# A change to a kernel

A Trainium2 kernel in Tile for eight cores. Each change is traced through the code before it is run; then its result is given, and at the end why.

## The inputs

From the reference program:

~~~python
D_MODEL = 1024
BATCH = 1
SEQ = 512
DEPTH = 1
N_MIXERS = 2
MEM_LEN = 256
D_FF = 2752
LN_EPS = 1e-5
ALPHA = (2 * DEPTH) ** 0.25
BETA_INIT = (8 * DEPTH) ** -0.25
GDN_HEADS = 6
GDN_DK = 128
GDN_DV = 128
GDN_W = GDN_HEADS * GDN_DV
GDN_CONV = 4
GDN_CHUNK = 64
DSA_HEADS = 12
DSA_DH = 64
DSA_W = DSA_HEADS * DSA_DH
DSA_KV_RANK = 256
IDX_HEADS = 8
IDX_DIM = 64
TOPK_MAX = 256
Q_BLOCK = 128
MEM_HEADS = 4
MEM_DH = 64
MEM_W = MEM_HEADS * MEM_DH
GDN_IN = 4 * GDN_W + 2 * GDN_HEADS + MEM_W
DSA_IN = DSA_W + DSA_KV_RANK + IDX_HEADS * IDX_DIM + IDX_DIM + IDX_HEADS + MEM_W
MIX_OUT = GDN_W + MEM_W
kernel_name = "hybrid_gdn_dsa_macaron_deepnorm"
~~~

The reference program's inputs, by name, type and shape, before any split over the cores:

~~~text
x: bfloat16 [1, 512, 1024]
mem: bfloat16 [1, 256, 1024]
l0_ffn1_w_in: bfloat16 [1024, 5504]
l0_ffn1_w_out: bfloat16 [2752, 1024]
l0_ln1_g: bfloat16 [1024]
l0_ln1_b: bfloat16 [1024]
l0_w_in: bfloat16 [1024, 3340]
l0_conv_w: bfloat16 [4, 2304]
l0_a_log: bfloat16 [6]
l0_dt_bias: bfloat16 [6]
l0_onorm_g: bfloat16 [128]
l0_w_mem_kv: bfloat16 [1024, 512]
l0_w_o: bfloat16 [1024, 1024]
l0_ln2_g: bfloat16 [1024]
l0_ln2_b: bfloat16 [1024]
l0_ffn2_w_in: bfloat16 [1024, 5504]
l0_ffn2_w_out: bfloat16 [2752, 1024]
l0_ln3_g: bfloat16 [1024]
l0_ln3_b: bfloat16 [1024]
l1_ffn1_w_in: bfloat16 [1024, 5504]
l1_ffn1_w_out: bfloat16 [2752, 1024]
l1_ln1_g: bfloat16 [1024]
l1_ln1_b: bfloat16 [1024]
l1_w_in: bfloat16 [1024, 1864]
l1_kv_norm_g: bfloat16 [256]
l1_w_uk: bfloat16 [12, 64, 256]
l1_w_uv: bfloat16 [12, 256, 64]
l1_kidx_ln_g: bfloat16 [64]
l1_kidx_ln_b: bfloat16 [64]
l1_w_mem_kv: bfloat16 [1024, 512]
l1_w_o: bfloat16 [1024, 1024]
l1_ln2_g: bfloat16 [1024]
l1_ln2_b: bfloat16 [1024]
l1_ffn2_w_in: bfloat16 [1024, 5504]
l1_ffn2_w_out: bfloat16 [2752, 1024]
l1_ln3_g: bfloat16 [1024]
l1_ln3_b: bfloat16 [1024]
~~~

## The kernel

This version passes the check below. Parts that the changes do not touch are left out, as marked.

~~~python
import numpy as np
import ml_dtypes
from concourse import mybir, bass
from concourse.libnrt import PhysicalAddress, get_dma_mask_from_physical, logical_to_physical_core_id
from concourse.kernels.custom_comms.operand import DstId, remote_transfer
ALPHA = 2.0 ** 0.25
G = [list(range(8))]
F32 = mybir.dt.float32
BF = mybir.dt.bfloat16
ACT = mybir.ActivationFunctionType
OP = mybir.AluOpType
AX = mybir.AxisListType
ET_ = mybir.EngineType
ALL = ("core_a", "core_b", "hbm")
FF = 344
KTS = [(0, 128), (128, 128), (256, 88)]
NLVL = 7
NENG = 8
KORD = [(b, h) for b in range(4) for h in range(2)]
def input_shard_spec():
    return {
        "l0_ffn1_w_out": (ALL, None),
        "l0_ffn2_w_out": (ALL, None),
    }
def _consts():
# ... lines 26 to 29 left out
    for lv in range(NLVL):
        b = 1 << lv
        j, i = p[:, None], p[None, :]
        lm.append(((j // (2 * b) == i // (2 * b)) & ((j // b) % 2 == 0) & ((i // b) % 2 == 1)).astype(np.float32))
    sel = np.zeros((128, 4, 64), np.float32)
    for c in range(4):
# ... lines 36 to 45 left out
    cf = np.concatenate([pm, pm4], axis=1).astype(np.float32)
    return cb, cf
def kernel(tc, ins, outs):
    nc = tc.nc
# ... lines 50 to 54 left out
    with tc.sbuf_pool(name="w", bufs=1) as wp, tc.sbuf_pool(name="s", bufs=1) as sp, \
            tc.psum_pool(name="pa", bufs=8) as pa, \
            tc.manual_schedule(engines={ET_.PE, ET_.Activation, ET_.DVE}):
        def A(shape=(128, 512), dt=F32, name="a"):
            return pa.tile(list(shape), dt, name=name, tag="a")
        def B(shape=(128, 512), dt=F32, name="b"):
            return pa.tile(list(shape), dt, name=name, tag="a")
        mm = nc.tensor.matmul
        nc.scalar.preload_act_table(ACT.Silu)
        wz = wp.tile([128, 512], BF, name="wz")
        nc.vector.memset(wz[:], 0.0)
        def warm(n):
            w = A(name="warm")
            for i in range(n):
                mm(w[:], lhsT=wz[:, 0:128], rhs=wz[:], start=True, stop=True)
        warm(7)
        cb = wp.tile([128, cb_np.shape[1]], BF, name="cb")
        nc.sync.dma_start(out=cb[:, 0:128], in_=cb_d[:, 0:128])
        x_d = ins["x"][0]
        xs = [sp.tile([128, 1024], BF, name=f"xs{c}", tag=f"xs{c}") for c in range(4)]
# ... lines 75 to 77 left out
        def load_wi(name, split):
            w = wp.tile([128, 8, 2 * FF], BF, name=name)
            src = ins[name].rearrange("(k p) f -> p k f", p=128)
            n = 8 // split
            for s in range(split):
                nc.sync.dma_start(out=w[:, s * n:(s + 1) * n, 0:FF], in_=src[:, s * n:(s + 1) * n, bass.ds(pid * FF, FF)])
                nc.sync.dma_start(out=w[:, s * n:(s + 1) * n, FF:2 * FF], in_=src[:, s * n:(s + 1) * n, bass.ds(pid * FF + 2752, FF)])
            return w
        def load_wo(name):
            w = wp.tile([128, 3, 1024], BF, name=name)
            nc.sync.dma_start(out=w[:, 0:2, :], in_=ins[name][0:256, :].rearrange("(k p) f -> p k f", p=128))
            nc.sync.dma_start(out=w[0:88, 2, :], in_=ins[name][256:344, :])
            return w
        wi1 = load_wi("l0_ffn1_w_in", 2)
        cw_s = sp.tile([12, 128], BF, name="cw_s")
# ... lines 93 to 96 left out
        cf = wp.tile([128, cf_np.shape[1]], F32, name="cf")
# ... lines 98 to 104 left out
        ro = so + 512
        nmask = cb[:, ro + 640:ro + 768]
        aI = [cb[:, ro + 128 + 256 * i:ro + 256 + 256 * i] for i in range(2)]
        aIw = [[cb[:, ro + 128 + 256 * i:ro + 384 + 256 * i], cb[:, ro + 256 * i:ro + 256 + 256 * i]] for i in range(2)]
        pmm, pm4 = [cf[:, 128 * i:128 * (i + 1)] for i in range(2)]
        onesb = wp.tile([128, 1], BF, name="onesb")
        nc.gpsimd.memset(onesb[:], 1.0)
        eps5 = wp.tile([128, 1], F32, name="eps5")
        nc.gpsimd.memset(eps5[:], 1e-5)
        phalf = wp.tile([128, 4], F32, name="phalf")
        nc.gpsimd.memset(phalf[:], 0.5)
        nmask0 = wp.tile([128, 128], BF, name="nmask0")
        nc.gpsimd.tensor_scalar(out=nmask0[:], in0=lmask[0], scalar1=30000.0, scalar2=-30000.0, op0=OP.mult, op1=OP.add)
        epsq = wp.tile([128, 1], F32, name="epsq")
        nc.gpsimd.memset(epsq[:], 1e-6 * 128e-5)
        xres = sp.tile([128, 512], BF, name="xres")
        for h in range(2):
            nc.sync.dma_start(out=xres[h * 64:(h + 1) * 64, :], in_=x_d[bass.ds(pid * 64, 64), h * 512:(h + 1) * 512])
        def load_ln(i, hold):
            g = wp.tile([128, 2, 256], BF, name=f"ln{i}")
            hold(g[:, :, 0:1])
            for j, nm in enumerate(("g", "b")):
                d = ins[f"l0_ln{i}_{nm}"]
                for q in range(4):
                    nc.sync.dma_start(out=g[q * 32:(q + 1) * 32, j, :], in_=d[q * 256:(q + 1) * 256].unsqueeze(0).to_broadcast([32, 256]))
            return g
        lnr_s = sp.tile([32, 128], BF, name="lnr_s")
        for i, nm in enumerate(("ln1_g", "ln1_b", "ln2_g", "ln2_b")):
            nc.sync.dma_start(out=lnr_s[i * 8:(i + 1) * 8, :], in_=ins["l0_" + nm].rearrange("(k p) -> k p", p=128))
        mem_s = sp.tile([128, 2, 1024], BF, name="mem_s")
        nc.sync.dma_start(out=mem_s[:], in_=ins["mem"][0].rearrange("(c p) d -> p c d", p=128))
        wkv = wp.tile([128, 8, 512], BF, name="wkv")
        nc.sync.dma_start(out=wkv[:], in_=ins["l0_w_mem_kv"].rearrange("(k p) f -> p k f", p=128))
        win = ins["l0_w_in"].rearrange("(k p) f -> p k f", p=128)
        wba = wp.tile([128, 8, 12], BF, name="wba")
        nc.sync.dma_start(out=wba[:], in_=win[:, :, 3072:3084])
        gp_b = sp.tile([128, 2, 6], BF, name="gp_b")
        nc.sync.dma_start(out=gp_b[:, 0, :], in_=ins["l0_a_log"][:].unsqueeze(0).to_broadcast([128, 6]))
        nc.sync.dma_start(out=gp_b[:, 1, :], in_=ins["l0_dt_bias"][:].unsqueeze(0).to_broadcast([128, 6]))
        wqm = wp.tile([128, 8, 256], BF, name="wqm")
        nc.sync.dma_start(out=wqm[:], in_=win[:, :, 3084:3340])
        wg = wp.tile([128, 4, 8, 128], BF, name="wg")
        def load_wg(m):
            nc.sync.dma_start(out=wg[:, m, :, :], in_=win[:, :, bass.ds(head * 128 + 768 * m, 128)])
        load_wg(1)
        ong_b = sp.tile([128, 1], BF, name="ong_b")
        nc.sync.dma_start(out=ong_b[:], in_=ins["l0_onorm_g"][:].unsqueeze(1))
        xT = sp.tile([128, 8, 512], BF, name="xT")
# ... lines 153 to 158 left out
        def pack_wi(wi, nm, k0, k1, cp):
            for o, c, n in ((0, 256, 64), (64, FF + 256, 64), (128, 320, 24), (160, FF + 320, 24)):
                cp(wrs[nm][:, k0:k1, o:o + n], wi[:, k0:k1, c:c + n])
        def wr_tile(nm):
            wrs[nm] = wp.tile([128, 8, 192], BF, name=f"wr{nm}", tag="wr")
            for o in (152, 184):
                nc.gpsimd.memset(wrs[nm][:, :, o:o + 8], 0.0)
# ... lines 166 to 169 left out
        def ffn_up(rhs, wi, nm):
            wr = wrs[nm]
            hT = sp.tile([128, 3, 512], BF, name=f"hT{nm}", tag="hT")
            ps = [[A(name="g"), A(name="u")] for _ in range(2)]
            pt, pa_mix = A((128, 256), name="gut"), A(name="gu")
            def full(m, j, i):
                k, r = rhs[i]
                mm(ps[m][j][:], lhsT=wi[:, k, j * FF + m * 128:j * FF + m * 128 + 128], rhs=r, start=(i == 0), stop=(i == 7))
            def mix(i):
                k, r = rhs[i]
                mm(pa_mix[:], lhsT=wr[:, k, 0:128], rhs=r, start=(i == 0), stop=(i == 7))
            def tail(i):
                k, r = rhs[i]
                n = r.shape[1] // 2
                for h in range(2):
                    mm(pt[h * 64:(h + 1) * 64, :], lhsT=wr[:, k, 128:192], rhs=r[:, h * n:(h + 1) * n], start=(i == 0), stop=(i == 7))
            def prod(o, g, u, sg):
                nc.scalar.activation(sg, g, ACT.Silu)
                nc.vector.tensor_tensor(out=o, in0=sg, in1=u, op=OP.mult)
# ... lines 189 to 195 left out
            sg = [sp.tile([128, 512], BF, name=f"sg{nm}{m}", tag=f"sg{m}") for m in range(3)]
# ... lines 197 to 203 left out
            sgt = sp.tile([128, 256], BF, name=f"sgt{nm}", tag="sgt")
# ... lines 205 to 209 left out
            for h in range(2):
                sl = slice(h * 256, (h + 1) * 256)
                prod(hT[0:64, 2, sl], pa_mix[0:64, sl], pa_mix[64:128, sl], sg[2][64:128, sl])
            return hT
        def down_pair(hT, wo, rhs, put, first, last):
            ys = [[A(name="y")] for _ in rhs]
# ... lines 216 to 231 left out
        def put2(dst, y, i):
            if len(y) == 2:
                nc.vector.tensor_copy(dst[:, 0:256], y[0][:])
                nc.scalar.copy(dst[:, 256:512], y[1][:])
            elif i == 0:
                nc.vector.tensor_copy(dst, y[0][:])
            else:
                nc.scalar.copy(dst, y[0][:])
        def scatter(cc, recv, send, i):
            return cc.remote_dma_broadcast_einops(recv.rearrange("p c f -> p (c f)"), send.rearrange("p c f -> p (c f)"),
                                                  remote_sem=cc.sems[i], rearrange="R (S t) f -> S (R t) f", sizes={"t": 16})
        sent = []
        def ffn_down(hT, wo, nm):
            ysend = [sp.tile([128, 4, 512], BF, name=f"ysend{nm}{j}", tag=f"ysend{j}") for j in range(2)]
            yrecv = [sp.tile([128, 4, 512], BF, name=f"yrecv{nm}{j}", tag=f"yrecv{j}") for j in range(2)]
            sent.extend(ysend)
            parts = [(0, 0, 4), (1, 0, 2), (1, 2, 4)]
            with tc.collective(replica_groups=G, shared_outs=[y[:] for y in yrecv], sems=3) as cc:
                incs = []
                def send():
                    j, a, b = parts[len(incs)]
                    incs.append(scatter(cc, yrecv[j][:, a:b], ysend[j][:, a:b], len(incs)))
                for j in range(2):
                    rr = lambda p, n, kt, j=j: wo[p:n, kt, :].rearrange("p (h j f) -> p h j f", h=2, j=2)[:, :, j, :]
# ... lines 256 to 259 left out
                for i, (j, a, b) in enumerate(parts):
                    cc.wait_inc(cc.sems[i], incs[i], acquire=[yrecv[j][:, a:b]])
            return yrecv
        def ffn_down_tok(hT, wo, nm):
            ysend = [sp.tile([128, 2, 1024], BF, name=f"ysend{nm}{p}", tag=f"ysend{p}") for p in range(2)]
            yrecv = [sp.tile([128, 2, 1024], BF, name=f"yrecv{nm}{p}", tag=f"yrecv{p}") for p in range(2)]
            parts = [(0, 0, 2), (1, 0, 1), (1, 1, 2)]
            with tc.collective(replica_groups=G, shared_outs=[y[:] for y in yrecv], sems=3) as cc:
                incs = []
                for t in range(4):
# ... lines 270 to 272 left out
                    if t > 0:
                        p, a, b = parts[len(incs)]
                        incs.append(scatter(cc, yrecv[p][:, a:b], ysend[p][:, a:b], len(incs)))
                for i, (p, a, b) in enumerate(parts):
                    cc.wait_inc(cc.sems[i], incs[i], acquire=[yrecv[p][:, a:b]])
            return yrecv
        def residual_tok(snd, p):
            z = A((128, 256), name=f"z{p}")
            for n, (i, b2) in enumerate([(i, b2) for i in range(2) for b2 in range(2)]):
                for q in range(4):
                    mm(z[q * 32:(q + 1) * 32, :], lhsT=snd[q % 2][:, b2, q // 2, p * 32:(p + 1) * 32], rhs=aIw[i][b2], start=(n == 0), stop=False)
            return z
        def sel_tok(z, yrecv, p):
            for c in range(2):
                for q in range(4):
                    mm(z[q * 32:(q + 1) * 32, :], lhsT=sel[c][:, 0:32], rhs=yrecv[p][:, c, q * 256:(q + 1) * 256], start=False, stop=(c == 1))
        def tok_stats(z, nm):
            return tok_rest(tok_bn(z, nm), nm)
        def tok_bn(z, nm):
            st = sp.tile([128, 6], F32, name=f"st{nm}")
            nc.vector.bn_stats(st[:], z[:])
            return st
        def tok_rest(st, nm):
            return tok_fin(tok_aggr(st, nm), nm)
        def tok_aggr(st, nm):
            mv = sp.tile([128, 2], F32, name=f"mv{nm}")
            nc.vector.bn_aggr(mv[:], st[:])
            return mv
        def tok_fin(mv, nm):
            nc.vector.scalar_tensor_tensor(out=mv[:, 1:2], in0=mv[:, 0:1], scalar=mv[:, 0:1], in1=mv[:, 1:2], op0=OP.mult, op1=OP.add)
            pst = B((128, 2), F32, "pst")
            mm(pst[:], lhsT=pm4, rhs=mv[:], start=True, stop=True)
            s = sp.tile([128, 4], F32, name=f"s{nm}")
            nc.vector.tensor_scalar(out=s[:, 1:2], in0=pst[:, 0:1], scalar1=pst[:, 0:1], scalar2=pst[:, 1:2], op0=OP.mult, op1=OP.subtract)
            nc.vector.tensor_copy(s[:, 0:1], pst[:, 0:1])
            nc.scalar.activation(s[:, 2:3], s[:, 1:2], ACT.Ln, scale=-1.0, bias=eps5[:])
            nc.scalar.activation(s[:, 3:4], s[:, 2:3], ACT.Exp, scale=-0.5)
            return s
        def residual_x():
            z = [A((128, 256), name=f"z{j}") for j in range(2)]
            for j in range(2):
                for i in range(2):
                    for h in range(2):
                        mm(z[j][h * 64:(h + 1) * 64, :], lhsT=aI[i][:, h * 64:(h + 1) * 64], rhs=xres[:, j * 256:(j + 1) * 256], start=(i == 0), stop=False)
            return z
        def residual_T(snd):
            z = [A((128, 256), name=f"z{j}") for j in range(2)]
            for j in range(2):
                for n, (i, b2) in enumerate([(i, b2) for i in range(2) for b2 in range(2)]):
                    for h in range(2):
                        mm(z[j][h * 64:(h + 1) * 64, :], lhsT=snd[j][:, b2, h, :], rhs=aIw[i][b2], start=(n == 0), stop=False)
            return z
        def sel_reduce(z, yrecv, j):
            for c in range(4):
                for h in range(2):
                    mm(z[j][h * 64:(h + 1) * 64, :], lhsT=sel[c], rhs=yrecv[j][:, c, h * 256:(h + 1) * 256], start=False, stop=(c == 3))
        def ln_stats(z, nm, between, after=None, pre=None):
            st = sp.tile([128, 2, 6], F32, name=f"st{nm}")
# ... lines 331 to 333 left out
            mv = sp.tile([128, 2], F32, name=f"mv{nm}")
# ... lines 335 to 341 left out
            s = sp.tile([128, 6], F32, name=f"s{nm}")
            nc.vector.tensor_tensor(out=s[:, 1:2], in0=mv[:, 0:1], in1=pst[:, 0:1], op=OP.subtract)
            nc.vector.scalar_tensor_tensor(out=s[:, 2:3], in0=s[:, 1:2], scalar=s[:, 1:2], in1=pst[:, 1:2], op0=OP.mult, op1=OP.add)
            nc.scalar.activation(s[:, 3:4], s[:, 2:3], ACT.Ln, bias=eps5[:])
            nc.scalar.activation(s[:, 4:5], s[:, 3:4], ACT.Exp, scale=-0.5)
            zc = sp.tile([128, 256], F32, name=f"zc{nm}", tag="zc")
            nc.vector.tensor_scalar(out=zc[:], in0=z[0][:], scalar1=pst[:, 0:1], scalar2=None, op0=OP.subtract)
            nc.vector.tensor_scalar(out=s[:, 0:1], in0=pst[:, 0:1], scalar1=-1.0, scalar2=None, op0=OP.mult)
            nc.scalar.mul(s[:, 5:6], s[:, 0:1], s[:, 4:5])
            return s, zc
        def ln_gather(z, szc, gT, nm, mid=None):
            s, zc = szc
            zn = sp.tile([128, 512], BF, name=f"zn{nm}", tag="zn")
            for b in range(2):
                sl = slice(b * 128, b * 128 + 128)
                nc.vector.tensor_scalar(out=zn[:, sl], in0=zc[:, sl], scalar1=s[:, 4:5], scalar2=None, op0=OP.mult)
            nc.scalar.activation(zn[:, 256:512], z[1][:], ACT.Identity, bias=s[:, 5:6], scale=s[:, 4:5])
            snd = [sp.tile([128, 2, 2, 64], BF, name=f"snd{nm}{i}") for i in range(2)]
            rcv = [sp.tile([128, 8, n], BF, name=f"rcv{nm}{i}", tag=f"rcv{i}") for i, n in enumerate((64, 64, 128, 128, 128))]
# ... lines 361 to 366 left out
            for b in range(4):
                k = b
                nc.vector.tensor_scalar(out=snd[b // 2][:, b % 2, 0, :], in0=tp[b][0][:, 0, :], scalar1=gT[:, 0, k:k + 1], scalar2=gT[:, 1, k:k + 1], op0=OP.mult, op1=OP.add)
                k = 4 + b
                nc.scalar.activation(snd[b // 2][:, b % 2, 1, :], tp[b][1][:, 0, :], ACT.Identity, bias=gT[:, 1, k:k + 1], scale=gT[:, 0, k:k + 1])
            return snd, rcv
        def gather(cc, rcv, snd):
            return [bcast(cc, i, rcv[i][:], snd[0][:, 0, i, :] if i < 2 else snd[(i - 1) // 2][:, (i - 1) % 2].rearrange("p h t -> p (h t)")) for i in range(5)]
        def piece(rcv, b, h):
            return rcv[b + 1][:, :, h * 64:(h + 1) * 64] if b else rcv[h][:, :, :]
        def bcast(cc, i, rcv, snd):
            return cc.remote_dma_broadcast_einops(rcv, snd, remote_sem=cc.sems[i], repeat="R p f -> S p R f")
        warm(1)
        hT1 = ffn_up([(k, xT[:, k, :]) for k in range(8)], wi1, 1)
        cwp = B((128, 12), BF, "cwp")
        nc.tensor.transpose(out=cwp[:], in_=cw_s[:], identity=idb[0:12, 0:12])
        cw = sp.tile([128, 12], F32, name="cw")
        nc.vector.tensor_copy(cw[:], cwp[:])
        diag = wp.tile([128, 12, 128], BF, name="diag")
        for i in range(12):
            nc.gpsimd.tensor_scalar(out=diag[:, i, :], in0=idb, scalar1=cw[:, i:i + 1], scalar2=None, op0=OP.mult)
        P1 = [{l: sp.tile([128, 2, 128], BF, name=f"P{g}_{l}") for l in range(1, NLVL)} for g in range(2)]
# ... lines 389 to 391 left out
        qz = sp.tile([128, 2, 128], BF, name="qz")
        nc.gpsimd.memset(qz[:], 0.0)
        raw = [sp.tile([128, 515], BF, name=f"raw{m}") for m in range(3)]
# ... lines 395 to 402 left out
        lnT = sp.tile([128, 4, 8], F32, name="lnT")
        nc.vector.tensor_copy(lnT[:], lnp[:].rearrange("p (a k) -> p a k", a=4))
        negA = sp.tile([128, 6], F32, name="negA")
        dtb = sp.tile([128, 6], F32, name="dtb")
        nc.vector.tensor_copy(dtb[:], gp_b[:, 1, :])
        z1 = residual_x()
        memT = sp.tile([128, 8, 256], BF, name="memT")
        def mem_t(k2):
            t = B((128, 2, 2, 128), BF, "mtp")
            for kk in range(2):
                for c in range(2):
                    nc.tensor.transpose(out=t[:, kk, c, :], in_=mem_s[:, c, (k2 * 2 + kk) * 128:(k2 * 2 + kk + 1) * 128], identity=idb)
            nc.scalar.copy(memT[:, k2 * 2:k2 * 2 + 2, :], t[:].rearrange("p a c t -> p a (c t)"))
        mem_t(0)
        mem_t(1)
# ... lines 418 to 420 left out
        def sel_z1(j):
            if j:
                sel_reduce(z1, yr1, 1)
                mem_t(3)
                nc.scalar.activation(negA[:], gp_b[:, 0, :], ACT.Exp)
        KT = sp.tile([128, 2, 256], BF, name="KT")
        Vm = sp.tile([128, 2, 256], BF, name="Vm")
        pk = A((128, 2, 256), F32, "pk")
        pkv = {}
        def mem_k(m, ks):
            for k in ks:
                mm(pk[:, m, :], lhsT=wkv[:, k, m * 128:(m + 1) * 128], rhs=memT[:, k, :], start=(k == 0), stop=(k == 7))
        def mem_v(mt, ks):
            if ks[0] == 0:
                pkv[mt] = A((128, 256), F32, "pv")
            for k in ks:
                mm(pkv[mt][:], lhsT=memT[:, k, mt * 128:(mt + 1) * 128], rhs=wkv[:, k, 256:512], start=(k == 0), stop=(k == 7))
            if ks[-1] == 7 and mt:
                acopy(Vm[:, mt, :], pkv[mt][:])
        LO, HI = range(4), range(4, 8)
        def after1():
            mem_k(0, HI)
            mem_k(1, LO)
# ... lines 444 to 448 left out
        grc = sp.tile([128, 8, 12], F32, name="grc")
        gsn = sp.tile([128, 2, 6], F32, name="gsn")
        with tc.collective(replica_groups=G, shared_outs=[r[:] for r in rcv1] + [grc[:]], sems=6) as cc:
# ... lines 452 to 455 left out
                    mm(pba[d * 64:(d + 1) * 64, :, :].rearrange("p a s -> p (a s)"), lhsT=snd1[b // 2][:, b % 2, h, :], rhs=wba[:, h * 4 + b, :], start=(i == 0), stop=(i == 7))
            gt = sp.tile([128, 5, 6], F32, name="gt")
            eb, zz, nz, ez, lz = [gt[:, i, :] for i in range(5)]
            nc.scalar.activation(eb, pba[:, 0, :], ACT.Exp, scale=-1.0)
            nc.vector.tensor_tensor(out=zz, in0=pba[:, 1, :], in1=dtb[:], op=OP.add)
            nc.vector.scalar_tensor_tensor(out=nz, in0=zz, scalar=-1.0, in1=zz, op0=OP.mult, op1=OP.min)
            pq = B((128, 2, 64), F32, "pq")
            for m in range(2):
                for i, (b, h) in enumerate(KORD):
                    mm(pq[:, m, :], lhsT=wqm[:, h * 4 + b, m * 128:(m + 1) * 128], rhs=snd1[b // 2][:, b % 2, h, :], start=(i == 0), stop=(i == 7))
            for hh in range(2):
                nc.vector.tensor_copy(qz[hh * 64:(hh + 1) * 64, :, hh * 64:(hh + 1) * 64], pq[hh * 64:(hh + 1) * 64, :, :])
            nc.scalar.activation(ez, nz, ACT.Exp)
            nc.scalar.activation(lz, ez, ACT.Ln, bias=1.0)
            nc.scalar.preload_act_table(ACT.Tanh)
            nc.vector.tensor_scalar(out=gsn[:, 0, :], in0=eb, scalar1=-1.0, scalar2=-1.0, op0=OP.mult, op1=OP.add)
            nc.vector.scalar_tensor_tensor(out=lz, in0=zz, scalar=0.0, in1=lz, op0=OP.max, op1=OP.add)
            nc.vector.scalar_tensor_tensor(out=gsn[:, 1, :], in0=lz, scalar=-1.0, in1=negA[:], op0=OP.mult, op1=OP.mult)
            incs.append(bcast(cc, 5, grc[:], gsn[:].rearrange("p a s -> p (a s)")))
            for i, r in enumerate(rcv1 + [grc]):
                cc.wait_inc(cc.sems[i], incs[i], acquire=[r[:]])
        pk2 = [A((128, 256), name="projk") for _ in range(2)]
        def stepk(ix):
            for i, g in ix:
                b, h = KORD[i]
                mm(pk2[g][:], lhsT=wg[:, 1, h * 4 + b, :], rhs=piece(rcv1, b, h)[:, g * 4:(g + 1) * 4, :], start=(i == 0), stop=(i == 7))
        both = lambda *ks: [(i, g) for i in ks for g in range(2)]
        stepk(both(0, 1))
        mem_v(0, range(4, 6))
        psc = A((128, 2, 256), F32, "psc")
        for m in range(2):
            mm(psc[:, m, :], lhsT=qz[:, m, :], rhs=KT[:, m, :], start=True, stop=True)
        stepk(both(2, 3, 4, 5))
        mem_v(0, range(6, 8))
        stepk([(6, 0), (7, 0), (6, 1), (7, 1)])
        nmx = sp.tile([128, 2], F32, name="nmx")
        nc.vector.tensor_reduce(out=nmx[:], in_=psc[:], axis=AX.X, op=OP.max, negate=True)
        pe_ = sp.tile([128, 2, 256], BF, name="pe_")
        sm = sp.tile([128, 4], F32, name="sm")
        for m in range(2):
            nc.scalar.activation(pe_[:, m, :], psc[:, m, :], ACT.Exp, bias=nmx[:, m:m + 1], accum_out=sm[:, m:m + 1])
        def proj_start(m):
            p = A(name="proj")
            def step(a, n):
                for i in range(a, a + n):
                    b, h = KORD[i]
                    mm(p[:], lhsT=wg[:, m, h * 4 + b, :], rhs=piece(rcv1, b, h), start=(i == 0), stop=(i == 7))
            return p, step
        sil = [sp.tile([128, 512], BF, name=f"sil{m}") for m in range(3)]
        th = [sp.tile([128, 512], F32, name=f"th{m}", tag=f"xs{m}") for m in range(4)]
        qT, kT, vT = sil
        H = lambda t, g: t[:, g * 256:(g + 1) * 256]
        C = lambda t, c: t[:, c * 128:(c + 1) * 128]
        def conv_mm(m, pc, a, n, js=range(4)):
            for j in js:
                mm(pc[:, a:a + n], lhsT=diag[:, j * 3 + m, :], rhs=raw[m][:, j + a:j + a + n], start=(j == 0), stop=(j == 3))
        def silu2(m, pc, a, n):
            nc.scalar.activation(th[m][:, a:a + n], pc[:, a:a + n], ACT.Tanh, scale=0.5)
            nc.vector.scalar_tensor_tensor(out=sil[m][:, a:a + n], in0=th[m][:, a:a + n], scalar=1.0, in1=pc[:, a:a + n], op0=OP.add, op1=OP.mult)
        gsel = sp.tile([128, 2, 4], F32, name="gsel")
        gv = grc[:].rearrange("p (c two) (w s) -> p two w c s", two=2, w=2)
        for hf in range(2):
            nc.vector.tensor_copy(gsel[hf * 64:(hf + 1) * 64].unsqueeze(3), gv[hf * 64:(hf + 1) * 64, hf, :, :, bass.ds(head, 1)])
        nrb, graw = gsel[:, 0, :], gsel[:, 1, :]
        nc.scalar.copy(raw[1][:, 3:259], pk2[0][:])
        nc.scalar.copy(Vm[:, 0, :], pkv[0][:])
        ghl = sp.tile([128, 2, 4], BF, name="ghl")
        nc.vector.tensor_copy(ghl[:, 0, :], graw)
        nc.vector.tensor_copy(raw[1][:, 259:515], pk2[1][:])
        nc.vector.tensor_tensor(out=ghl[:, 1, :], in0=graw, in1=ghl[:, 0, :], op=OP.subtract)
        nc.vector.reciprocal(sm[:, 2:4], sm[:, 0:2])
        for m in range(2):
            nc.gpsimd.tensor_scalar(out=pe_[:, m, :], in0=pe_[:, m, :], scalar1=sm[:, 2 + m:3 + m], scalar2=None, op0=OP.mult)
        gx = sp.tile([128, 3, 4], F32, name="gx")
        ngx = sp.tile([128, 4], F32, name="ngx")
        pRs = []
        def gate_rows(masked, nc_=4):
            p = A((128, nc_, 128), F32, "pR")
            for c in range(nc_):
                for i in range(2):
                    mm(p[:, c, :], lhsT=ghl[:, i, c:c + 1].to_broadcast([128, 128]), rhs=mask01, start=(i == 0), stop=(i == 1 and masked is None))
                if masked is not None:
                    mm(p[:, c, :], lhsT=idb, rhs=masked, start=False, stop=True)
            pRs.append(p)
            return p
        wo_t = wp.tile([128, 8, 1024], BF, name="wo_t")
        wi2 = wp.tile([128, 8, 2 * FF], BF, name="wi2")
        wo2 = wp.tile([128, 3, 1024], BF, name="wo2")
        def hold(ap):
            if len(ap.shape) == 3:
                nc.gpsimd.tensor_copy(ap, rcv1[4][:, 0, 0:2].unsqueeze(2))
            else:
                nc.gpsimd.tensor_copy(ap, rcv1[4][0:1, 0, 0:1])
        hold(wg[0:1, 3, 0, 0:1])
        load_wg(3)
        hold(wo_t[0:1, 0, 0:1])
        nc.sync.dma_start(out=wo_t[:], in_=ins["l0_w_o"].rearrange("(k p) f -> p k f", p=128))
        hold(wi2[0:1, 0, 0:1])
        hold(wi2[0:1, 0, FF:FF + 1])
        src = ins["l0_ffn2_w_in"].rearrange("(k p) f -> p k f", p=128)
        nc.sync.dma_start(out=wi2[:, :, 0:FF], in_=src[:, :, bass.ds(pid * FF, FF)])
        nc.sync.dma_start(out=wi2[:, :, FF:2 * FF], in_=src[:, :, bass.ds(pid * FF + 2752, FF)])
        hold(wo2[0:1, 0, 0:1])
        hold(wo2[0:1, 2, 0:1])
        nc.sync.dma_start(out=wo2[:, 0:2, :], in_=ins["l0_ffn2_w_out"][0:256, :].rearrange("(k p) f -> p k f", p=128))
        nc.sync.dma_start(out=wo2[0:88, 2, :], in_=ins["l0_ffn2_w_out"][256:344, :])
        ln3 = load_ln(3, hold)
        sq = sp.tile([128, 512], BF, name="sq")
        cols = sp.tile([128, 5, 4], F32, name="cols")
        ss, sb, w_c, wn, v_c = [cols[:, i, :] for i in range(5)]
        eg = sp.tile([128, 3, 4], F32, name="eg")
        ET = sp.tile([128, 4, 128], F32, name="ET")
        ETm = sp.tile([128, 2, 128], F32, name="ETm")
        NT = sp.tile([128, 4, 128], BF, name="NT")
        NTm = [sp.tile([128, 4, 128], BF, name=f"NTm{l}") for l in range(NLVL)]
        mb2 = lambda l: lmask[l].unsqueeze(1).to_broadcast([128, 2, 128])
        idb2 = idb.unsqueeze(1).to_broadcast([128, 2, 128])
        Z = [sp.tile([128, 2, 128], BF, name=f"Z{g}") for g in range(2)]
        X = [sp.tile([128, 2, 128], BF, name=f"X{g}") for g in range(2)]
        pA_ = [None, None]
        pss = [None, None]
        pcK = [None, None]
        pq_, stepq = proj_start(0)
        pv_, stepv = proj_start(2)
        def vcopy(o, i):
            nc.vector.tensor_copy(o, i)
        def acopy(o, i):
            nc.scalar.copy(o, i)
        def x0(g):
            p = A((128, 2, 128), F32, "pX0")
            for i in range(2):
                mm(p[:, i, :], lhsT=Z[g][:, i, :], rhs=idb, start=True, stop=True)
            (acopy if g == 0 else vcopy)(X[g][:], p[:])
        def conv_k(g):
            pcK[g] = A((128, 256), name=f"pcK{g}")
            for j in range(4):
                mm(pcK[g][:], lhsT=diag[:, j * 3 + 1, :], rhs=raw[1][:, j + g * 256:j + g * 256 + 256], start=(j == 0), stop=(j == 3))
        def silk(g):
            nc.scalar.activation(H(th[1], g), pcK[g][:], ACT.Tanh, scale=0.5)
            nc.vector.scalar_tensor_tensor(out=H(kT, g), in0=H(th[1], g), scalar=1.0, in1=pcK[g][:], op0=OP.add, op1=OP.mult)
        def sqk(g):
            nc.scalar.activation(H(sq, g), H(kT, g), ACT.Square)
        def kk(g):
            pA_[g] = A((128, 2, 128), F32, "pA_")
            for i in range(2):
                mm(pA_[g][:, i, :], lhsT=C(kT, 2 * g + i), rhs=C(kT, 2 * g + i), start=True, stop=True)
        def k2(g):
            pss[g] = B((128, 2), F32, "pss")
            for i in range(2):
                mm(pss[g][:, i:i + 1], lhsT=C(sq, 2 * g + i), rhs=onesb[:], start=True, stop=True)
        def et(g):
            for c in (2 * g, 2 * g + 1):
                nc.scalar.activation(ET[:, c, :], pRs[1][:, c, :], ACT.Exp, bias=ngx[:, c:c + 1])
        def wcols(g):
            cs = slice(2 * g, 2 * g + 2)
            nc.vector.scalar_tensor_tensor(out=sb[:, cs], in0=pss[g][:], scalar=4e-6, in1=nrb[:, cs], op0=OP.add, op1=OP.mult)
            nc.vector.reciprocal(wn[:, cs], sb[:, cs])
        def sscols(g):
            cs = slice(2 * g, 2 * g + 2)
            nc.vector.tensor_scalar(out=ss[:, cs], in0=pss[g][:], scalar1=4e-6, scalar2=None, op0=OP.add)
        def nt_a(g):
            cs = slice(2 * g, 2 * g + 2)
            for i in range(2):
                c = 2 * g + i
                nc.vector.scalar_tensor_tensor(out=NT[:, c, :], in0=pA_[g][:, i, :], scalar=wn[:, c:c + 1], in1=ET[:, c, :], op0=OP.mult, op1=OP.mult)
        def nt_b(g):
            cs = slice(2 * g, 2 * g + 2)
            for l in (0, 1):
                if l == 1:
                    nc.vector.tensor_tensor(out=Z[g][:], in0=NTm[0][:, cs], in1=idb2, op=OP.add)
                nc.vector.tensor_tensor(out=NTm[l][:, cs], in0=NT[:, cs], in1=mb2(l), op=OP.mult)
        stepq(0, 1)
        conv_k(0)
        conv_k(1)
        pg = B((128, 4), F32, "pg")
        for i in range(2):
            mm(pg[:], lhsT=mask01, rhs=ghl[:, i, :], start=(i == 0), stop=(i == 1))
        pRm = gate_rows(nmask0[:], 2)
        gate_rows(nmask)
        silk(0)
        nc.vector.tensor_scalar(out=ngx[:], in0=pg[:], scalar1=-1.0, scalar2=None, op0=OP.mult)
        silk(1)
        sqk(0)
        for c in range(2):
            nc.scalar.activation(ETm[:, c, :], pRm[:, c, :], ACT.Exp, bias=ngx[:, c:c + 1])
        et(0)
        sqk(1)
        et(1)
        kk(0)
        k2(0)
        stepq(1, 1)
        stepq(2, 1)
        wcols(0)
        kk(1)
        stepq(3, 1)
        k2(1)
        gate_rows(None)
        for c in range(2):
            nc.vector.scalar_tensor_tensor(out=NTm[0][:, c, :], in0=pA_[0][:, c, :], scalar=wn[:, c:c + 1], in1=ETm[:, c, :], op0=OP.mult, op1=OP.mult)
        nc.vector.tensor_tensor(out=Z[0][:], in0=NTm[0][:, 0:2], in1=idb2, op=OP.add)
        nt_a(0)
        nc.vector.tensor_tensor(out=NTm[1][:, 0:2], in0=NT[:, 0:2], in1=mb2(1), op=OP.mult)
        sscols(0)
        stepq(4, 2)
        nc.vector.tensor_copy(gx[:, 0, :], pg[:])
        nc.vector.tensor_copy(gx[:, 2, :], pRs[1][:, :, 127])
        nc.vector.tensor_tensor(out=gx[:, 1, :], in0=gx[:, 2, :], in1=gx[:, 0, :], op=OP.subtract)
        eR = sp.tile([128, 4, 128], F32, name="eR")
        x0(0)
        wcols(1)
        nt_a(1)
        sscols(1)
        nc.gpsimd.tensor_scalar(out=w_c, in0=wn, scalar1=-1.0, scalar2=None, op0=OP.mult)
        nc.gpsimd.tensor_tensor(out=v_c, in0=ss, in1=phalf[:], op=OP.pow)
        qdT = sp.tile([128, 512], BF, name="qdT")
        sqq = sp.tile([128, 512], BF, name="sqq")
        QKT = sp.tile([128, 4, 128], BF, name="QKT")
        RHS = sp.tile([128, 4, 256], BF, name="RHS")
        Kd = sp.tile([128, 4, 128], BF, name="Kd")
        Gt = sp.tile([128, 512], F32, name="Gt")
        ong = sp.tile([128, 1], F32, name="ong")
        nc.gpsimd.tensor_copy(ong[:], ong_b[:])
        kt_s = sp.tile([128, 4, 128], BF, name="kt_s")
        omT = sp.tile([128, 2, 64], BF, name="omT")
        pT = sp.tile([128, 2, 2, 128], BF, name="pT")
        T = {}
        MM = 0.263
        def work():
            stepq(6, 1); yield MM
            stepq(7, 1); yield MM
            for i in range(8):
                stepv(i, 1); yield MM
                if i < 2:
                    nc.scalar.copy(raw[0][:, 3 + i * 256:259 + i * 256], H(pq_, i))
            for g in range(2):
                nc.scalar.copy(raw[2][:, 3 + g * 256:259 + g * 256], H(pv_, g))
            ktp = B((128, 4, 128), BF, "ktp")
            for c in range(4):
                nc.tensor.transpose(out=ktp[:, c, :], in_=C(kT, c), identity=idb)
            nc.vector.tensor_copy(kt_s[:], ktp[:])
            bc = lambda i: eg[:, i, :].unsqueeze(2).to_broadcast([128, 4, 128])
            nc.gpsimd.tensor_tensor(out=RHS[:, :, 128:256], in0=kt_s[:], in1=bc(0), op=OP.mult)
            nc.gpsimd.tensor_tensor(out=Kd[:], in0=kt_s[:], in1=bc(1), op=OP.mult)
            yield MM
            pc = [A((128, 256), name=f"pcQ{g}") for g in range(2)]
            for g in range(2):
                for j in range(4):
                    mm(pc[g][:], lhsT=diag[:, j * 3, :], rhs=raw[0][:, j + g * 256:j + g * 256 + 256], start=(j == 0), stop=(j == 3))
                    if j == 1:
                        yield MM
                nc.scalar.activation(H(qT, g), pc[g][:], ACT.Silu)
                yield MM
            nc.scalar.activation(sqq[:], qT[:], ACT.Square, scale=1.31072 ** 0.5)
            nc.gpsimd.tensor_tensor(out=qdT[:], in0=qT[:], in1=eR[:].rearrange("p c t -> p (c t)"), op=OP.mult)
            pc = [A((128, 256), name=f"pcV{g}") for g in range(2)]
            for g in range(2):
                for j in range(4):
                    mm(pc[g][:], lhsT=diag[:, j * 3 + 2, :], rhs=raw[2][:, j + g * 256:j + g * 256 + 256], start=(j == 0), stop=(j == 3))
                    if j == 1:
                        yield MM
                nc.scalar.activation(H(vT, g), pc[g][:], ACT.Silu)
                yield MM
            pQ = A((128, 4, 128), F32, "pQ")
            for c in range(4):
                mm(pQ[:, c, :], lhsT=C(kT, c), rhs=C(qT, c), start=True, stop=True)
            nc.vector.tensor_tensor(out=QKT[:], in0=pQ[:], in1=ET[:], op=OP.mult)
            yield MM
            vtp = [B((128, 2, 128), BF, f"vtp{g}") for g in range(2)]
            for c in range(4):
                nc.tensor.transpose(out=vtp[c // 2][:, c % 2, :], in_=C(vT, c), identity=idb)
            for c in range(4):
                if c < 2:
                    nc.scalar.mul(RHS[:, c, 0:128], vtp[c // 2][:, c % 2, :], v_c[:, c:c + 1])
                else:
                    nc.vector.tensor_scalar(out=RHS[:, c, 0:128], in0=vtp[c // 2][:, c % 2, :], scalar1=v_c[:, c:c + 1], scalar2=None, op0=OP.mult)
            yield MM
        def work2():
            pgt, sg_ = proj_start(3)
            for i in range(7):
                sg_(i, 1); yield MM
            sg_(7, 1)
            nc.scalar.activation(Gt[:], pgt[:], ACT.Silu)
            yield MM
        wk = [work(), work2()]
        credit = [0.0]
        def fill(t=0.3):
            credit[0] += t
            while credit[0] > 0 and wk:
                d = next(wk[0], None)
                if d is None:
                    wk.pop(0)
                else:
                    credit[0] -= d
        def drain(n):
            while len(wk) > n:
                for _ in wk[0]:
                    pass
                wk.pop(0)
            credit[0] = 0.0
        def cols_of(t, l, odd):
            return t.rearrange("p i (n two b) -> p i n two b", two=2, b=1 << l)[:, :, :, odd, :]
        def cview(t, l):
            return t.rearrange("p i (n b) -> p i n b", b=1 << l)
        def p_step(g, l, cp=None):
            p = cview(A((128, 2, 64), F32, "pP")[:], l)
            xe = cols_of(X[g][:], l, 0)
            for i in range(2):
                mm(p[:, i], lhsT=NTm[l][:, 2 * g + i, :], rhs=xe[:, i], start=True, stop=True)
            (cp or (acopy if g == 0 else vcopy))(cols_of(P1[g][l][:], l, 0), p)
        def y_step(g, l, cp=None):
            pe1 = cols_of(P1[g][l][:], l, 0)
            if l < NLVL - 1:
                xe = cols_of(X[g][:], l, 0)
                p = cview(A((128, 2, 64), F32, "pX")[:], l)
                for i in range(2):
                    mm(p[:, i], lhsT=idb, rhs=xe[:, i], start=True, stop=False)
                    mm(p[:, i], lhsT=Z[g][:, i, :], rhs=pe1[:, i], start=False, stop=True)
                (cp or acopy)(xe, p)
            zo = cols_of(Z[g][:], l, 1)
            p = cview(A((128, 2, 64), F32, "pZ")[:], l)
            for i in range(2):
                mm(p[:, i], lhsT=P1[g][l][:, i, :], rhs=zo[:, i], start=True, stop=True)
            nc.vector.tensor_tensor(out=zo, in0=p, in1=zo, op=OP.add)
        UW = sp.tile([128, 4, 256], BF, name="UW")
        U = lambda c: UW[:, c, 0:128]
        W = lambda c: UW[:, c, 128:256]
        MT = sp.tile([128, 2, 128], BF, name="MT")
        PT = sp.tile([128, 4, 128], BF, name="PT")
        S = [None] + [sp.tile([128, 128], BF, name=f"S{c}") for c in (1, 2, 3)]
        pU = [None] * 4
        def u_mm(c):
            pU[c] = A((128, 256), F32, "pU")
            mm(pU[c][:], lhsT=Z[c // 2][:, c % 2, :], rhs=RHS[:, c, :], start=True, stop=True)
        def u_ev(c):
            if c % 2 == 0:
                nc.vector.tensor_scalar(out=UW[:, c, :], in0=pU[c][:], scalar1=w_c[:, c:c + 1], scalar2=None, op0=OP.mult)
            else:
                nc.scalar.mul(UW[:, c, :], pU[c][:], w_c[:, c:c + 1])
        def s_mm(c):
            p = A((128, 128), F32, "pS")
            mm(p[:], lhsT=Kd[:, c, :], rhs=U(c), start=True, stop=(c == 0))
            if c > 0:
                mm(p[:], lhsT=MT[:, c - 1, :], rhs=S[c][:], start=False, stop=True)
            (vcopy if c == 2 else acopy)(S[c + 1][:], p[:])
        def m_mm(c):
            p = A((128, 128), F32, "pM")
            mm(p[:], lhsT=W(c), rhs=Kd[:, c, :], start=True, stop=True)
            nc.vector.scalar_tensor_tensor(out=MT[:, c - 1, :], in0=idb, scalar=eg[:, 2, c:c + 1], in1=p[:], op0=OP.mult, op1=OP.subtract)
        def p_mm(c):
            p = A((128, 128), F32, "pPT")
            mm(p[:], lhsT=W(c), rhs=QKT[:, c, :], start=True, stop=True)
            nc.vector.tensor_tensor(out=PT[:, c, :], in0=C(qdT, c), in1=p[:], op=OP.subtract)
        osq = sp.tile([128, 512], BF, name="osq")
        ob_ = sp.tile([128, 512], F32, name="ob_", tag="xs0")
        rs2 = sp.tile([128, 512], F32, name="rs2", tag="xs1")
        osend = sp.tile([128, 512], BF, name="osend")
        def o_mm(p, i, c):
            mm(p[:, i, :], lhsT=U(c), rhs=QKT[:, c, :], start=True, stop=(c == 0))
            if c > 0:
                mm(p[:, i, :], lhsT=S[c][:], rhs=PT[:, c, :], start=False, stop=True)
        def rms_a(p, sl):
            p = p[:].rearrange("p c t -> p (c t)")
            nc.scalar.activation(osq[:, sl], p, ACT.Square)
        def rms_g(p, sl):
            p = p[:].rearrange("p c t -> p (c t)")
            nc.vector.scalar_tensor_tensor(out=ob_[:, sl], in0=p, scalar=ong[:], in1=Gt[:, sl], op0=OP.mult, op1=OP.mult)
        pms = {}
        def rms_q(sl):
            pms[sl.start] = A((128, sl.stop - sl.start), F32, "pms")
            mm(pms[sl.start][:], lhsT=o1024, rhs=sqq[:, sl], start=True, stop=False)
        def rms_ln(sl):
            mm(pms[sl.start][:], lhsT=o128, rhs=osq[:, sl], start=False, stop=True)
            nc.scalar.activation(rs2[:, sl], pms[sl.start][:], ACT.Ln, bias=epsq[:])
        def rms_exp(sl):
            nc.scalar.activation(rs2[:, sl], rs2[:, sl], ACT.Exp, scale=-0.5)
            nc.vector.tensor_tensor(out=osend[:, sl], in0=ob_[:, sl], in1=rs2[:, sl], op=OP.mult)
        fill()
        p_step(0, 1)
        nc.scalar.activation(eg[:], gx[:], ACT.Exp)
        fill()
        y_step(0, 1)
        nt_b(1)
        for l in range(2, NLVL):
            for g in range(2):
                cs = slice(2 * g, 2 * g + 2)
                nc.gpsimd.tensor_tensor(out=NTm[l][:, cs], in0=NT[:, cs], in1=mb2(l), op=OP.mult)
        fill()
        p_step(0, 2)
        fill()
        x0(1)
        y_step(0, 2)
        nc.scalar.activation(eR[:], pRs[2][:], ACT.Exp)
        nc.scalar.preload_act_table(ACT.Silu)
        fill()
        for l in range(1, 5):
            cp = vcopy if l == 1 else None
            p_step(1, l, cp)
            fill()
            p_step(0, l + 2, cp)
            fill()
            y_step(1, l, cp)
            fill()
            y_step(0, l + 2, cp)
            fill()
        drain(1)
        u_mm(0); u_mm(1)
        u_ev(0); u_ev(1)
        p_step(1, 5)
        fill(0.3)
        s_mm(0)
        m_mm(1)
        y_step(1, 5)
        fill(0.3)
        p_mm(1)
        pOa = A((128, 2, 128), F32, "pOa")
        pOb = A((128, 1, 128), F32, "pOb")
        pOc = A((128, 1, 128), F32, "pOc")
        o_mm(pOa, 0, 0)
        p_step(1, 6, vcopy)
        s_mm(1)
        fill(0.3)
        o_mm(pOa, 1, 1)
        y_step(1, 6)
        lo, hi = slice(0, 256), slice(256, 512)
        rms_a(pOa, lo)
        drain(0)
        u_mm(2); u_mm(3)
        u_ev(2); u_ev(3)
        nc.scalar.preload_act_table_set("natural_log_exp_and_others")
        ppt = B((128, 2, 2, 128), BF, "ppt")
        for m in range(2):
            for mt in range(2):
                nc.tensor.transpose(out=ppt[:, m, mt, :], in_=pe_[:, m, mt * 128:(mt + 1) * 128], identity=idb)
        rms_q(lo)
        m_mm(2)
        p_mm(2)
        p_mm(3)
        s_mm(2)
        o_mm(pOb, 0, 2)
        nc.vector.tensor_copy(pT[:], ppt[:])
        rms_a(pOb, slice(256, 384))
        rms_ln(lo)
        mem_v(1, range(0, 3))
        o_mm(pOc, 0, 3)
        rms_a(pOc, slice(384, 512))
        rms_g(pOa, lo)
        rms_exp(lo)
        rms_q(hi)
        mem_v(1, range(3, 6))
        rms_ln(hi)
        rms_g(pOb, slice(256, 384))
        rms_g(pOc, slice(384, 512))
        rms_exp(hi)
        mem_v(1, range(6, 8))
        z2 = residual_T(snd1)
        po = B((128, 2, 128), F32, "po")
        for m in range(2):
            for mt in range(2):
                mm(po[:, m, :], lhsT=Vm[:, mt, m * 128:(m + 1) * 128], rhs=pT[:, m, mt, :], start=(mt == 0), stop=(mt == 1))
        for hh in range(2):
            nc.vector.tensor_copy(omT[hh * 64:(hh + 1) * 64, :, :], po[hh * 64:(hh + 1) * 64, :, hh * 64:(hh + 1) * 64])
        warm(1)
        wr_tile(2)
        pack_wi(wi2, 2, 0, 8, nc.scalar.copy)
        orecv = sp.tile([128, 8, 64], BF, name="orecv")
        with tc.collective(replica_groups=G, shared_outs=[orecv[:]], sems=1) as cc:
            inc = cc.remote_dma_broadcast_einops(orecv[:], osend[:], remote_sem=cc.sems[0], rearrange="R p (S t) -> S p R t")
            cc.wait_inc(cc.sems[0], inc, acquire=[orecv[:]])
        def w_o(j, kts):
            for kt in kts:
                l = omT[:, kt - 6, :] if kt >= 6 else orecv[:, kt, :]
                for h in range(2):
                    mm(z2[j][h * 64:(h + 1) * 64, :], lhsT=l, rhs=wo_t[:, kt, h * 512 + j * 256:h * 512 + (j + 1) * 256], start=False, stop=(kt == 5))
# ... lines 929 to 939 left out
        for b, h in KORD:
            rhs2.append((h * 4 + b, piece(rcv2, b, h).rearrange("p r (c t) -> p c r t", c=4)))
        fin = [sp.tile([128, 8, 256], BF, name=f"fin{j}") for j in range(2)]
        for j in range(2):
            nc.gpsimd.memset(fin[j][:], 0.0)
        lnv = sp.tile([128, 2, 256], BF, name="lnv")
# ... lines 946 to 949 left out
        x3b = [sp.tile([128, 256], BF, name=f"x3b{p}") for p in range(2)]
        z3 = [residual_tok(snd2, 0)]
        sel_tok(z3[0], yr2, 0)
        z3.append(residual_tok(snd2, 1))
        s3 = [tok_stats(z3[0], "30")]
        tf = [sp.tile([128, 256], F32, name=f"tf{p}") for p in range(2)]
        def centre(p):
            nc.vector.scalar_tensor_tensor(out=tf[p][:], in0=z3[p][:], scalar=s3[p][:, 0:1], in1=lnv[:, 0, :], op0=OP.subtract, op1=OP.mult)
        def scale(p):
            nc.vector.scalar_tensor_tensor(out=x3b[p][:], in0=tf[p][:], scalar=s3[p][:, 3:4], in1=lnv[:, 1, :], op0=OP.mult, op1=OP.add)
# ... lines 960 to 963 left out
        scale(0)
        s3.append(tok_fin(mv, "31"))
        centre(1)
        scale(1)
# ... lines 968 to 988 left out
~~~

## The check

Each version is built for the chip and then run in the instruction-level simulator with its race detector on. The run must end, and the outputs must be finite and agree with the reference within bounds. A version can fail by a data race, a semaphore race, a deadlock, NaN or inf, wrong values, a read of memory that it has not written, or a refusal by the build. The simulator fills memory that was never written with NaN and refuses most reads of bytes that still belong to an earlier tile. Tile gives a tile its slot at its first write; tiles of one tag take their slots in the order in which the code first writes them, while other ready work may be reordered; a deadlock over slots is found when the kernel is built.

## Change 1, to the kernel above

~~~diff
--- before.py
+++ after.py
@@ -529,15 +529,15 @@
         gx = sp.tile([128, 3, 4], F32, name="gx")
         ngx = sp.tile([128, 4], F32, name="ngx")
         pRs = []
-        def gate_rows(masked, nc_=4):
-            p = A((128, nc_, 128), F32, "pR")
-            for c in range(nc_):
+        def gate_rows(masked, p=None, cs=range(4)):
+            if p is None:
+                p = A((128, 4, 128), F32, "pR")
+                pRs.append(p)
+            for c in cs:
                 for i in range(2):
                     mm(p[:, c, :], lhsT=ghl[:, i, c:c + 1].to_broadcast([128, 128]), rhs=mask01, start=(i == 0), stop=(i == 1 and masked is None))
                 if masked is not None:
                     mm(p[:, c, :], lhsT=idb, rhs=masked, start=False, stop=True)
-            pRs.append(p)
-            return p
         wo_t = wp.tile([128, 8, 1024], BF, name="wo_t")
         wi2 = wp.tile([128, 8, 2 * FF], BF, name="wi2")
         wo2 = wp.tile([128, 3, 1024], BF, name="wo2")
@@ -596,7 +596,8 @@
         def sqk(g):
             nc.scalar.activation(H(sq, g), H(kT, g), ACT.Square)
         def kk(g):
-            pA_[g] = A((128, 2, 128), F32, "pA_")
+            if g:
+                pA_[g] = A((128, 2, 128), F32, "pA_")
             for i in range(2):
                 mm(pA_[g][:, i, :], lhsT=C(kT, 2 * g + i), rhs=C(kT, 2 * g + i), start=True, stop=True)
         def k2(g):
@@ -605,7 +606,7 @@
                 mm(pss[g][:, i:i + 1], lhsT=C(sq, 2 * g + i), rhs=onesb[:], start=True, stop=True)
         def et(g):
             for c in (2 * g, 2 * g + 1):
-                nc.scalar.activation(ET[:, c, :], pRs[1][:, c, :], ACT.Exp, bias=ngx[:, c:c + 1])
+                nc.scalar.activation(ET[:, c, :], pRs[0][:, c, :], ACT.Exp, bias=ngx[:, c:c + 1])
         def wcols(g):
             cs = slice(2 * g, 2 * g + 2)
             nc.vector.scalar_tensor_tensor(out=sb[:, cs], in0=pss[g][:], scalar=4e-6, in1=nrb[:, cs], op0=OP.add, op1=OP.mult)
@@ -630,8 +631,11 @@
         pg = B((128, 4), F32, "pg")
         for i in range(2):
             mm(pg[:], lhsT=mask01, rhs=ghl[:, i, :], start=(i == 0), stop=(i == 1))
-        pRm = gate_rows(nmask0[:], 2)
-        gate_rows(nmask)
+        pAR = A((128, 4, 128), F32, "pAR")
+        pRm = pAR[:, 0:2, :]
+        pA_[0] = pAR[:, 2:4, :]
+        gate_rows(nmask0[:], pRm, range(2))
+        gate_rows(nmask, None, range(2))
         silk(0)
         nc.vector.tensor_scalar(out=ngx[:], in0=pg[:], scalar1=-1.0, scalar2=None, op0=OP.mult)
         silk(1)
@@ -639,10 +643,11 @@
         for c in range(2):
             nc.scalar.activation(ETm[:, c, :], pRm[:, c, :], ACT.Exp, bias=ngx[:, c:c + 1])
         et(0)
+        kk(0)
+        k2(0)
+        gate_rows(nmask, pRs[0], range(2, 4))
         sqk(1)
         et(1)
-        kk(0)
-        k2(0)
         stepq(1, 1)
         stepq(2, 1)
         wcols(0)
@@ -658,7 +663,7 @@
         sscols(0)
         stepq(4, 2)
         nc.vector.tensor_copy(gx[:, 0, :], pg[:])
-        nc.vector.tensor_copy(gx[:, 2, :], pRs[1][:, :, 127])
+        nc.vector.tensor_copy(gx[:, 2, :], pRs[0][:, :, 127])
         nc.vector.tensor_tensor(out=gx[:, 1, :], in0=gx[:, 2, :], in1=gx[:, 0, :], op=OP.subtract)
         eR = sp.tile([128, 4, 128], F32, name="eR")
         x0(0)
@@ -844,7 +849,7 @@
         fill()
         x0(1)
         y_step(0, 2)
-        nc.scalar.activation(eR[:], pRs[2][:], ACT.Exp)
+        nc.scalar.activation(eR[:], pRs[1][:], ACT.Exp)
         nc.scalar.preload_act_table(ACT.Silu)
         fill()
         for l in range(1, 5):
~~~

### Trace

1. The hunks, in order.
 - `gate_rows(masked, p=None, cs=range(4))`: it allocates and appends to `pRs` only when `p is None`, writes the columns in `cs`, and returns nothing.
 - `kk`: the allocation of `pA_[g]` now happens only for g = 1.
 - `et`: reads `pRs[0]` in place of `pRs[1]`.
 - A new tile `pAR` (128, 4, 128) F32, tag "a", is split into `pRm = pAR[:, 0:2, :]` and `pA_[0] = pAR[:, 2:4, :]`; the nmask rows are made for columns 0 and 1 only.
 - `kk(0)` and `k2(0)` move ahead of `sqk(1)`, followed by `gate_rows(nmask, pRs[0], range(2, 4))`.
 - `gx[:, 2, :]` reads `pRs[0]`; `eR` reads `pRs[1]`.

2. Names and indices. The calls of `gate_rows` run in the order `(nmask0[:], pRm, range(2))`, `(nmask, None, range(2))`, `(nmask, pRs[0], range(2, 4))`, `(None)`.
 - The first has p given, so nothing is appended. The second appends the nmask tile as `pRs[0]`. The third appends nothing. The fourth appends the unmasked tile as `pRs[1]`.
 - The readers are `et` (nmask rows, index 0), `gx[:, 2, :]` (nmask rows, index 0) and `eR` (unmasked, index 1). All three match.
 - The dropped return value had one user, `pRm = gate_rows(nmask0[:], 2)`, and that line is replaced by a slice of `pAR`.
 - `pRm[:, c, :]` and `pA_[0][:, i, :]` now index a view rather than a tile. The same kind of double slicing stands in `w_c[:, c:c + 1]`, where `w_c` is `cols[:, 2, :]`, and access patterns accept it.

3. Is every byte written before its first read?
 - `pRm` columns 0 and 1 are written for c = 0, 1 by three matmuls each: ghl hi with start=True, ghl lo with start=False and stop=False, then idb × nmask0 with stop=True. The `ETm` activations read exactly these two columns.
 - `pRs[0]` columns 0 and 1 are written before `et(0)`, which reads c = 0, 1. Columns 2 and 3 are written by the third call, which stands before `et(1)`, the reader of c = 2, 3. `gx[:, 2, :]` reads column 127 of all four blocks, later still.
 - In the third call `ghl[:, i, c:c + 1]` runs with c = 2 and 3, so the gate column matches the destination block.
 - `pA_[0]` is assigned before `kk(0)`, which writes i = 0, 1 into `pAR` blocks 2 and 3. The `NTm[0]` and `nt_a(0)` reads come after.
 No unwritten read remains.

4. Bank size: 4 × 128 × 4 = 2048 bytes, so `pAR` fills exactly one bank, and `pRm` and `pA_[0]` share it. Does `kk(0)` with start=True damage `pRm`? The Trainium skill's page on PSUM says that a first matmul clears the written bits of the whole bank over the quadrants it touches, but leaves the data. Damage would need an accumulation group still open in that bank. Both `pRm` groups have issued their idb matmul before `kk(0)`, and PE keeps the written order here, as `manual_schedule` names it; by the TensorE page matmuls start and complete in program order. Each `kk` group is a single matmul with start and stop. No partial sum is lost.

5. The same question for the split `pRs[0]`. The c = 2 start clears the bits of columns 0 and 1 while their data is still needed by `gx[:, 2, :]`. No matmul later accumulates into columns 0 or 1, so the data stays as finished. In the third call c = 2 runs three matmuls to its stop, then c = 3 does, so no two groups are open together.

6. Bank conflicts. New pairs on one bank, among them:
 - ACT reads `pRm` for `ETm` while PE may start `kk(0)` on the other half of `pAR`.
 - ACT reads `pRs[0]` columns 0 and 1 in `et(0)` while PE may start columns 2 and 3.
 The columns are disjoint, yet the PSUM page says a different address in one bank and quadrant still collides. Tile tracks overlap by bank inside one tensor and orders any two engines there; `pRm` and `pA_[0]` are views of the one tile `pAR`, so the pair is ordered. `kk(0)` gets a wait on the second `ETm` activation, and the third `gate_rows` call a wait on `et(0)`. Both readers precede those writers in the code, so the edges point the right way.

7. Do those new waits form a cycle?
 - ACT order: tanh 0, tanh 1, `sqk(0)`, ETm 0, ETm 1, `et(0)`, `sqk(1)`, `et(1)`.
 - DVE order: silk product 0, `ngx`, silk product 1, then `wcols(0)`.
 - PE order: conv, `pg`, `pRm` rows, `pRs[0]` 0:2, `kk(0)`, `k2(0)`, `pRs[0]` 2:4, `stepq(1)`, `stepq(2)`, `kk(1)`, `stepq(3)`, `k2(1)`, `gate_rows(None)`.
 ETm and `et(0)` need only `pRm`, `pRs[0]` 0:2 and `ngx`, and `ngx` needs `pg`; all precede `kk(0)` on PE. `k2(0)` needs `sqk(0)`, which needs product 0, which needs `pcK[0]`. `et(1)` needs the 2:4 rows, whose wait is on `et(0)`, earlier on ACT. Every edge goes back in time.

8. Slots of tag "a", 8 in all, counted from `pq_`: `pq_` 1, `pcK0` 2, `pcK1` 3, `pg` 4, `pAR` 5, `pRs[0]` 6, `pss0` 7, `pA_[1]` 8, `pss1` 9, `pRs[1]` 10.
 - Earlier tiles (`psc`, `pk2`, `pkv[0]`) have their last readers emitted before `stepq(0, 1)`.
 - The ninth and tenth take the slots of `pcK0` and `pcK1`, freed by the silk products, which wait on nothing after `pcK1` on PE.
 - The live set is then `pq_`, `pg`, `pAR`, `pRs[0]`, `pss0`, `pA_[1]`, `pss1`, `pRs[1]`: exactly 8.
 The next first write is `pX0` in `x0(0)`. It needs `Z[0]` from DVE. `nt_a(0)` frees `pAR`, and `sscols(0)` frees `pss0`; neither needs any PE work after `x0(0)`, because ET blocks 0 and 1, `wn` and `pA_[0]` are ready by then.

9. Is the longer life of `pAR` a loss against before? The former `pRm` slot came back after ETm, while `pA_[0]` took another until `nt_a(0)`. Now one slot lasts until `nt_a(0)`. At the peak the count is still 8, and one tile fewer is first written. The later sequence from `x0(0)` on finds the same tiles alive (`pq_`, `pRs[1]` until `eR`).

10. Operands. The `NTm[0]` product has `pA_[0]` in PSUM and `ETm` in SBUF, one PSUM tensor input, as the rule asks. Matmul outputs are F32 and 128 columns wide, within one bank. ACT reads F32 PSUM. GpSimd touches none of the moved tiles. Partition starts are all 0.

11. Weighing. The riskiest new access is `kk(0)` writing into the bank that the ETm activations read. It closes through the single tile `pAR = A((128, 4, 128), F32, "pAR")`, on which Tile orders the two engines, and through the stop matmul of each `pRm` group. The slot count reaches 8 but is released by `nt_a(0)` without depending on `x0(0)`. None of the left-out lines falls within this stretch of code. The forecast is a pass.

Verdict before the run: it passes the check (chance of passing: 94 in 100).

### Result

The version passed the check.

## Why change 1 passed

A near version read memory that it had not written, or went out of bounds:

~~~text
concourse.bass_interp.WorkerFailure: Worker process crashed during simulation: 1 (exit code 1), 2 (exit code 1), 3 (exit code 1), 4 (exit code 1), 5 (exit code 1), 6 (exit code 1), 7 (exit code 1), 8 (exit code 1)
Worker 1 raised RuntimeError: Attempt to read data for psum tensor pR_746 (id: 52) accessed memory that's potentially conflicting with
- y_390 (line 59, id: 21)
(The other workers' errors are in this exception's `raised`, and on stderr.)
~~~

From that version to this one:

~~~diff
--- before.py
+++ after.py
@@ -644,9 +644,9 @@
             nc.scalar.activation(ETm[:, c, :], pRm[:, c, :], ACT.Exp, bias=ngx[:, c:c + 1])
         et(0)
-        sqk(1)
-        et(1)
         kk(0)
         k2(0)
         gate_rows(nmask, pRs[0], range(2, 4))
+        sqk(1)
+        et(1)
         stepq(1, 1)
         stepq(2, 1)
~~~

The easiest place to break is the split of the nmask tile. `gate_rows(nmask, None, range(2))` fills only blocks 0 and 1 of `pRs[0]`. `et(1)` reads blocks 2 and 3 through `pRs[0][:, c, :]`. The line that keeps it right is `gate_rows(nmask, pRs[0], range(2, 4))`, written before `et(1)`; Tile then orders the read behind those matmuls.

The near version has `sqk(1)` and `et(1)` before `kk(0)`, `k2(0)` and that call, and this is the whole difference between the two. Its first read of blocks 2 and 3 then has no earlier writer to wait for. The message says a read of `pR_746` touched memory conflicting with `y_390`, a tile from `down_pair`, whose tiles also use tag "a". The reader is `et(1)`: of the two lines that moved, only it reads a `pR` tile, and every other read of one stands after its writer in both versions. The deciding rule comes from the check's text: a tile's slot is given at its first write, and most reads of bytes still belonging to an earlier tile are refused.

The other new sharing, `pRm` and `pA_[0]` in `pAR`, holds because Tile orders the two engines on that one tile, and because each `pRm` group ends with `mm(p[:, c, :], lhsT=idb, rhs=masked, start=False, stop=True)` before `kk(0)`. By the PSUM page a start clears bits, not data. The run reported no conflict there.

The trace in hindsight. The forecast was right. Step 3 decided it: it placed the `range(2, 4)` call before `et(1)`, the exact order the near version lacks.

Step 10 is false in "Matmul outputs are F32 and 128 columns wide": the moved `k2(0)` writes `pss[g][:, i:i + 1]`, 1 column each; all remain inside one bank, so nothing follows.

Step 8 is false in saying that the silk products wait on nothing after `pcK1` on PE. In step 7's own DVE order product 1 stands behind `ngx`, which reads `pg`, and the matmuls of `pg` follow `pcK1`. They still precede the ninth and tenth tiles on PE, so no cycle follows.

Recounted: `pAR` is 4 × 128 × 4 = 2048 bytes, and step 8's ten tiles less the two `pcK` give 8 live.

Step 4's claim that PE keeps the written order because of `manual_schedule` is a reading of the code. The pass settles steps 6 to 8 for the build and the simulator: no conflict, cycle or slot deadlock was found. The chip was not run.

To carry over. When one call that fills a tile is split into partial fills, match each reader's block indices to the fill that writes them and check that this fill stands before the reader in the code.
